# A change to a kernel

A Trainium2 kernel in raw Bass. Each change is traced through the code before it is run; then its result is given, and at the end why.

## The inputs

From the reference program:

~~~python
D_MODEL = 1024
BATCH = 1
SEQ = 512
DEPTH = 1
MLA_HEADS = 8
MLA_NOPE = 64
MLA_ROPE = 32
MLA_QK = MLA_NOPE + MLA_ROPE
MLA_V = 64
MLA_W = MLA_HEADS * MLA_V
MLA_Q_RANK = 256
MLA_KV_RANK = 128
ROPE_THETA = 10000.0
Q_BLOCK = 128
RWKV_HEADS = 8
RWKV_N = 64
RWKV_W = RWKV_HEADS * RWKV_N
DECAY_LORA = 64
AAA_LORA = 64
GATE_LORA = 128
MIX_W = MLA_W + RWKV_W
MLA_IN = MLA_Q_RANK + MLA_KV_RANK + MLA_ROPE
RWKV_IN = 3 * RWKV_W + DECAY_LORA + AAA_LORA + GATE_LORA
IN_W = MLA_IN + RWKV_IN
N_GROUPS = 4
EXPERTS_PER_GROUP = 8
N_EXPERTS = N_GROUPS * EXPERTS_PER_GROUP
TOP_K = 2
D_EXPERT = 256
NORM_EPS = 1e-6
LNX_EPS = 64e-5
DEPTH_2 = 2
DA_HEADS = 4
DA_QK_DIM = 64
DA_V_DIM = 2 * DA_QK_DIM
RET_HEADS = 4
RET_QK_DIM = 64
RET_V_DIM = 64
RET_CHUNK = 128
SC_WIDTH = 256
SC_GROUPS = 4
CONV_W = 3
D_FF = 2816
REL_BUCKETS = 32
REL_MAX_DIST = 128
EPS = 1e-6
N_BRANCH = 3
DA_QK_W = DA_HEADS * 2 * DA_QK_DIM
DA_V_W = DA_HEADS * DA_V_DIM
RET_QK_W = RET_HEADS * RET_QK_DIM
def setup_inputs(seed=0):
    out = dict(first_inputs(seed))
    for name, value in second_inputs(seed + 1).items():
        if name != "x":
            out[name + "_2"] = value
    return out
def setup_inputs(seed=0):
    import zlib
    import numpy as np
    out = dict(_drawn_inputs(seed))
    spreads = {}
    factors = {'g_cq': 2.941,
     'rw_w2': 2.778,
     'rw_k_k': 4.054,
     'rw_k_a': 4.206,
     'rw_lnx_g': 3.236,
     'rw_lnx_b': 3.528,
     'b_group': 4.934,
     'b_expert': 3.555,
     'b_gate_2': 8.0,
     'da_q_norm_g_2': 8.0,
     'da_k_norm_g_2': 8.0,
     'da_lambda_2': 3.966,
     'da_subln_g_2': 5.196,
     'ret_norm_g_2': 7.346,
     'sc_conv_b_2': 8.0,
     'ffn_conv_b_2': 8.0}
    for name, (base, spread) in spreads.items():
        noise = np.random.default_rng([zlib.crc32(name.encode()), seed]).standard_normal(out[name].shape)
        drawn = base * np.exp(spread * noise) if base else spread * noise
        out[name] = __import__('jax').numpy.asarray(drawn.astype(out[name].dtype))
    for name, factor in factors.items():
        out[name] = (out[name] * factor).astype(out[name].dtype)
    return out
~~~

## The kernel

This version passes the check below. Parts that the changes do not touch are left out, as marked.

~~~python
import itertools
from contextlib import ExitStack
import numpy as np
import concourse.bass as bass
from concourse import mybir
F32 = mybir.dt.float32
F32R = mybir.dt.float32r
I32 = mybir.dt.int32
ALU = mybir.AluOpType
ACT = mybir.ActivationFunctionType
AX = mybir.AxisListType
P = 128
T = 512
NT = T // P
D = 1024
KD = D // P
EPS = 1e-6
NEG = -1.0e30
HM, NOPE, ROPE = 8, 64, 32
QK = NOPE + ROPE
QR, KVR = 256, 128
HR, RN = 8, 64
RW = HR * RN
LNX_EPS = 64e-5
CH = 64
NCH = T // CH
EXP_NEG_HALF = 0.6065306597126334
NG, EG, NE, DE = 4, 8, 32, 256
CAP = 64
NPAIR = NE // 2
ROWS = NE * CAP
RM = 12
RF = 6
L2 = 2
DH, DQ, DV = 4, 64, 128
RH, RQ = 4, 64
SCW = 256
DFF = 2816
KF = DFF // P
R = 6
ARENA = 55 * 512 + 4
TPS = 8
SMALL_PAD = 144
MATRIX_COLS = [("ident", 128), ("ones", 128), ("blk64", 128)]
TABLE_COLS = [("perm64", 128), ("ret_decay", 4 * 512), ("ret_cos", 512), ("ret_sin", 512)]
CONST_COLS = MATRIX_COLS + TABLE_COLS
MASKS = ["upper", "upper_eq", "lower", "lev1", "lev1T", "lev2", "lev4", "lev8", "lev16", "lev32", "eye"]
EARLY_COLS = [("perm96", 128)] + [(name, 64) for name in MASKS] + [
    ("causal", 512), ("scan_keep", 512), ("inv_freq", 1), ("iota32", 32), ("iota4", 4), ("spare_row", 8), ("row_index", NPAIR), ("row_names", P), ("filling", 124)]
P1_COLS = [("g_mix", 8), ("g_cq", 2), ("g_ckv", 1), ("g_qn", 1), ("g_kn", 1), ("g_mla_out", 4),
           ("mu", 14), ("w0", 4), ("a0", 4), ("k_k", 4), ("k_a", 4), ("r_k", 4), ("lnx_g", 4),
           ("lnx_b", 4), ("g_ffn", 8), ("b_route", 36), ("w_route", 8 * 36)]
W1_COLS = [("uq", 2 * 768), ("uk", 512), ("uv", 512), ("w2a2", 512), ("g2", 512)]
P2_COLS = [("g_mix", 8), ("b_gate", 24), ("gq", 1), ("gk", 1), ("subln", 1), ("retg", 1), ("scw", 6),
           ("scb", 2), ("g_ffn", 8), ("fcw", 66), ("fcb", 22), ("lam_init", 1), ("one_minus", 1),
           ("lam", 256)]
def offsets(cols):
    at, out = 0, {}
    for name, n in cols:
        out[name] = (at, n)
        at += n
    return out, at
# ... lines 63 to 70 stand in the diff
BIAS_BESIDE = (10, 11, 12, 13)
THIRD_SLOT_BEHIND = 4
SPLIT_FROM, SPLIT_SETS = 6, 3
def split_slot(s):
    return 2 * (s % SPLIT_SETS)
def loads_before(g):
    return g // R + 1 - (2 if g >= SPLIT_FROM else 0)
def ends_pair(unit):
    return unit[0] % 2 == 1 and unit[1] == NT - 1
LEVELS = (2, 4, 8, 16, 32)
PRODUCTS = {"abT": ("AT", "BT"), "ab": ("BT", "AT"), "ak": ("KT", "AT"), "br": ("BT", "RT"), "kr": ("KT", "RT")}
LATENT = {0: (0, 1, 2, 3), 1: (4, 5), 2: (6,), 3: (7,)}
WITH_LATENT = {6: 5, 7: 6}
def latent_pieces(c):
    for m in LATENT[c]:
        last = WITH_LATENT.get(m, 4)
        yield "latent", m, (0, 1)
        yield "latent", m, tuple(range(2, last))
def rwkv_prepare(c):
    piece, land = latent_pieces(c), iter(LATENT[c])
    parts = ["rows", "latent", "decay", "latent", "mix", "root", "factors", "landed", "late", "first", "second", "masks",
             ("cross", 2), "others", ("grow", 2), "hats", "bonus", "turned", "keyed"]
    if c == 0:
        parts = ["rows", "decay", "latent", "latent", "mix", "latent", "latent", "root", "landed", "latent", "latent", "factors", "landed",
                 "late", "first", "second", "landed", "masks", ("cross", 2), "others", ("grow", 2), "hats", "bonus", "turned",
                 "latent", "latent", "keyed"]
    for lev in LEVELS[1:]:
        parts += [("cross", lev), ("grow", lev)]
        if lev == 4 and c == 0:
            parts += ["landed"]
        if lev == 4 and c == 1:
            parts[-1:] = ["latent", ("grow", 4), "latent"]
        if lev == 8 and c == 1:
            parts[-1:] = ["landed", ("grow", 8)]
    for part in parts + ["read"]:
        if part == "latent":
            yield next(piece)
        elif part == "landed":
            yield part, next(land), 0
        else:
            yield (part[0], c, part[1]) if part[0] in ("cross", "grow") else (part, c, 0)
def rwkv_scan(c):
    for n in range(NCH):
        yield "step", c, n
        yield "state", c, n
    for part in ("mean", "spread", "output"):
        yield part, c, 0
STEPS_BEHIND = ["rows", "decay", "mix", "root", "factors", "late", ("grow", 2), "bonus", "turned", "keyed", ("cross", 4), ("grow", 4),
                ("cross", 8), ("grow", 8), ("cross", 16), ("grow", 16)]
NORM_BEHIND = {("cross", 32): ("mean",), ("grow", 32): ("spread",), "read": ("output",)}
EARLY_PIECES = [(m, k, x) for m in range(8) for k in range(WITH_LATENT.get(m, 4), 7) for x in range(2)]
EARLY_PIECES[4:8] = EARLY_PIECES[6:8] + EARLY_PIECES[4:6]
EARLY_AFTER = {("grow", 3, 32): 2, ("spread", 2, 0): 2, ("read", 3, 0): 2, ("state", 3, NCH - 1): 2, ("mean", 3, 0): 4}
EARLY_AFTER.update({(part, 3, n): 1 for part in ("step", "state") for n in range(NCH - 1)})
EARLY_AFTER["step", 3, NCH - 1] = 1
EARLY_AFTER["step", 3, 0] = EARLY_AFTER["state", 3, 1] = 2
def rwkv_order():
    pieces = iter(EARLY_PIECES)
    def early(segment):
        yield segment
        for _ in range(EARLY_AFTER.get(segment, 0)):
            m, k, x = next(pieces)
            yield "early", m, (k, x)
    yield from rwkv_prepare(0)
    for c in range(3):
        scan = rwkv_scan(c)
        for segment in rwkv_prepare(c + 1):
            yield from early(segment)
            part = (segment[0], segment[2]) if segment[0] in ("cross", "grow") else segment[0]
            for _ in range(STEPS_BEHIND.count(part)):
                yield from early(next(scan))
            for _ in NORM_BEHIND.get(part, ()):
                yield from early(next(scan))
    for segment in rwkv_scan(3):
        if segment[0] == "output":
            for m, k, x in pieces:
                yield "early", m, (k, x)
        yield from early(segment)
def rwkv_jobs(part, c, n):
    if part == "early":
        return [f"wq{c}"] if n == (WITH_LATENT.get(c, 4), 0) else []
# ... lines 152 to 161 left out
def job_names():
    a = ["win0", "ssq1"]
    a += [f"win{m}" for m in range(1, 4)]
    a += ["cqss", "ckvss", "win4", "win5"]
    a += [f"vm{i}" for i in range(NT)] + ["krp"]
    for h in range(HM):
        a += [f"q{h}", f"k{h}"] + ([f"win{6 + h}"] if h < WIN_BESIDE_HEADS else []) + [f"qss{h}", f"kss{h}", f"qp{h}"]
    units = [(h, i) for h in range(HM) for i in range(NT)]
    for n in range(len(units) + AHEAD + 1):
        if n < len(units):
            a.append("ms%d_%d" % units[n])
        if n in WIN_BESIDE_UNITS and WIN_BESIDE_UNITS[n][1][0] == 0:
            a.append(f"win{WIN_BESIDE_UNITS[n][0]}")
# ... lines 175 to 198 left out
    for n in range(len(dunits)):
# ... lines 200 to 204 left out
        l += AMID.get(n, [])
# ... lines 206 to 215 left out
def build(nc, ts_, out):
    jobs = job_names()
    JOB = {name: (sec, n) for sec, names in jobs.items() for n, name in enumerate(names)}
# ... lines 219 to 226 left out
    last_user = {"A": [f"win{m}" for m in range(18)] + [f"wo{m}" for m in range(8)],
# ... lines 228 to 250 left out
    with ExitStack() as ctx:
# ... lines 252 to 274 left out
        with nc.sbuf_tensor("arena", [P, ARENA], F32) as arena:
# ... lines 276 to 314 left out
        class Engine:
# ... lines 316 to 329 left out
            def taken(self, job):
                b, n = self.use(job)
                return FREE[JOB[job][0]][b], n + 1 + (JOB[job][0] == "F")
# ... lines 333 to 345 left out
            def tells(self, name):
                posts[name] = posts.get(name, 0) + 1
# ... lines 348 to 357 left out
        V, S, G = nc.vector, nc.scalar, nc.gpsimd
# ... lines 359 to 379 left out
        def log_of(sc, o, ps, eps, scale=1.0):
# ... lines 381 to 403 left out
        W = {n: arena[:, m0 + 512 * i:m0 + 512 * (i + 1)] for i, n in enumerate(names)}
        for i, n in enumerate(("ST", "US")):
# ... lines 406 to 408 left out
        W.update(YB=W["GS"], MT=W["LW"], TT=W["A"], TKA=W["KK"], KH=W["KK"], KT=W["KP"], BT=W["B"], XX=W["SQ"], MK=W["RS"],
                 BH=W["ENL"], AT=W["ELX"])
# ... lines 411 to 437 left out
        def latent_half(pe, m, ks):
            w = out_weights(pe, m)
            if ks[0] == 0:
# ... lines 441 to 443 left out
            for k in ks:
                if k >= 4:
                    pe.e.wait_ge(*pe.nth("rw_out", k - 3))
                i = mm(bank_of(f"wp{m}")[:, :], w[:, k, :], H[:, k, :], start=k == 0, stop=k == WITH_LATENT.get(m, 4) - 1)
            if ks[-1] == WITH_LATENT.get(m, 4) - 1:
                i.then_inc(pe.fills(f"wp{m}"), 1)
        def pe_A(pe):
            e = pe.e
            def project(m, ks=range(KD)):
                if m >= SPLIT_FROM:
                    return project_split(m, ks)
                if ks[0] == 0:
# ... lines 456 to 459 left out
                    if m >= 5:
                        pe.e.wait_ge(*pe.emptied(f"win{m}"))
                w = ring[:, m % R, :].rearrange("p (k n) -> p k n", k=TPS)
                ps = bank_of(f"win{m}")
                o = ps[64:96, :] if m == 3 else ps[:, :]
                for k in ks:
# ... lines 466 to 472 left out
                if ks[-1] == KD - 1:
                    i.then_inc(pe.fills(f"win{m}"), 1)
            def project_split(m, ks):
                r = split_slot(m)
                wh, wl = (ring_low[:, r + x, :].rearrange("p (k n) -> p k n", k=TPS) for x in (1, 0))
                if ks[0] == 0:
                    pe.e.wait_ge(*pe.nth("in_split", splits_before(m)))
                    pe.e.wait_ge(*pe.emptied(f"win{m}"))
                ps = bank_of(f"win{m}")
                for k in ks:
# ... lines 483 to 487 left out
                if ks[-1] == KD - 1:
                    i.then_inc(pe.fills(f"win{m}"), 1)
# ... lines 490 to 515 left out
            for h in range(HM):
# ... lines 517 to 524 left out
                if h < WIN_BESIDE_HEADS:
                    project(6 + h, range(0, 4))
                for j, x in enumerate("qk"):
# ... lines 528 to 532 left out
                if h < WIN_BESIDE_HEADS:
# ... lines 534 to 565 left out
            for n in range(len(units1) + AHEAD + 1):
                if n < len(units1):
                    scores(n)
                if n in WIN_BESIDE_UNITS:
                    project(*WIN_BESIDE_UNITS[n])
# ... lines 571 to 658 left out
        def rwkv_pe(pe, part, c, n):
# ... lines 660 to 728 left out
            elif part == "read":
# ... lines 730 to 733 left out
                for i_ in range(NT):
                    for hh in range(2):
                        for pp, tp in enumerate(halves_):
# ... lines 737 to 782 left out
            elif part == "early":
                m, (k, x) = c, n
                w = out_weights(pe, m)
                first = WITH_LATENT.get(m, 4)
# ... lines 787 to 794 left out
                pe.e.wait_ge(*pe.emptied(f"gm{c}"))
                pe.e.wait_ge(*pe.taken(f"cy{c}_{NCH - 1}"))
                mm(bank_of(f"gm{c}")[:, :], cc("blk64"), W["YS"], start=True, stop=True).then_inc(pe.fills(f"gm{c}"), 1)
            elif part == "spread":
                pe.e.wait_ge(*pe.emptied(f"gv{c}"))
                pe.e.wait_ge(*pe.nth("gnsq", c + 1))
                mm(bank_of(f"gv{c}")[:, :], cc("blk64"), W["GS"], start=True, stop=True).then_inc(pe.fills(f"gv{c}"), 1)
        def turn_feature(pe, c, x, src):
            pe.e.wait_ge(*pe.emptied(f"rt{c}_{x}"))
            ps = bank_of(f"rt{c}_{x}")
            for i_ in range(NT):
                i = nc.tensor.transpose(ps[:, i_ * P:(i_ + 1) * P], src[:, i_ * P:(i_ + 1) * P], ident)
            i.then_inc(pe.fills(f"rt{c}_{x}"), 1)
        def block_products(ps, left, right):
            for hh in range(2):
                for i_ in range(NT):
                    for tp in halves_:
                        i = mm(ps[tp, blk(hh, i_)], left[tp, blk(hh, i_)], right[tp, blk(hh, i_)], start=True, stop=True)
            return i
        def act_A(sc):
            e = sc.e
            for c in range(KD):
                if c % 2 == 0:
                    e.wait_ge(x_quarter[c // 2], 16 if c else 32)
                act_(Q1[:, c, :], X[:, c, :], ACT.Square).then_inc(sc.tells("sq1"), 1)
            log_exp_tables()
            sc.e.wait_ge(*sc.filled("ssq1"))
            ps = bank_of("ssq1")
            sc.e.wait_ge(*sc.nth("columns", 3))
            log_of(sc, TM[:, 5, :], ps[:, :], EPS, 1.0 / D)
            sc.e.wait_ge(sc.chain, sc.n)
            inverse_root(TM[:, 5, :]).then_inc(sc.takes("ssq1"), 1)
            for m in range(3):
                sc.e.wait_ge(*sc.taken(f"win{m}"))
                act_(TM[:, m, :], CQ[:, m, :], ACT.Square).then_inc(sc.tells("cqsq"), 1)
            for n, o in enumerate((COS, SIN)):
                sc.e.wait_ge(*sc.nth("angles", n + 1))
                act_(o[0:QK, 0, :], o[0:QK, 0, :], ACT.Sin).then_inc(sc.tells("sines"), 1)
            log_exp_tables()
            def feature_out(m):
                sc.e.wait_ge(*sc.filled(f"win{m}"))
                ps = bank_of(f"win{m}")
                act_(RAW[:, {4: 12, 5: 13}.get(m, m - 6), 1:513], ps[:, :], ACT.Copy).then_inc(sc.takes(f"win{m}"), 1)
            for j, (x, n, k) in enumerate((("cqss", QR, 3), ("ckvss", KVR, 4))):
                sc.e.wait_ge(*sc.filled(x))
                ps = bank_of(x)
                log_of(sc, TM[:, k, :], ps[:, :], EPS, 1.0 / n)
                sc.e.wait_ge(sc.chain, sc.n)
                inverse_root(TM[:, k, :]).then_inc(sc.takes(x), 1)
            feature_out(4)
            feature_out(5)
            for i_ in range(NT):
                sc.e.wait_ge(*sc.filled(f"vm{i_}"))
                ps = bank_of(f"vm{i_}")
                act_(VT1[:, i_, :], ps[:, :], ACT.Copy).then_inc(sc.takes(f"vm{i_}"), 1)
            for h in range(HM):
                for j, x in enumerate("qk"):
                    sc.e.wait_ge(*sc.taken(f"{x}{h}"))
                    if h:
                        sc.e.wait_ge(*sc.filled(f"{x}ss{h - 1}"))
                    w = QK if x == "q" else NOPE
                    act_(TM[0:w, j, :], (Q1 if x == "q" else K1)[0:w, h, :], ACT.Square).then_inc(sc.tells("qksq"), 1)
                for j, x in enumerate("qk"):
                    sc.e.wait_ge(*sc.filled(f"{x}ss{h}"))
                    ps = bank_of(f"{x}ss{h}")
                    if h:
                        sc.e.wait_ge(*sc.nth("qkn", 3 * h - 2 + 2 * j))
                    log_of(sc, TM[0:QK, 2 + j, :], ps[0:QK, :], EPS, 1.0 / QK)
                    sc.e.wait_ge(sc.chain, sc.n)
                    inverse_root(TM[0:QK, 2 + j, :]).then_inc(sc.takes(f"{x}ss{h}"), 1)
                if h < WIN_BESIDE_HEADS:
                    feature_out(6 + h)
            for n, (h, i_) in enumerate(units1):
                sc.e.wait_ge(*sc.nth("mmax", n + 1))
                w = (i_ + 1) * P
                s = SU[n % 4][:, 0:w]
                act_(s, s, ACT.Exp, bias=unit_col("neg", n), accum=unit_col("sum", n)).then_inc(sc.tells("mexp"), 1)
                if n >= AHEAD:
                    mla_turned(sc, n - AHEAD)
                if n in WIN_BESIDE_UNITS and WIN_BESIDE_UNITS[n][1][-1] == KD - 1:
                    feature_out(WIN_BESIDE_UNITS[n][0])
                if n % 2 == 0 and SHIFT_ORDER[n // 2] is not None:
                    c, done = SHIFT_ORDER[n // 2], n // 2 - SHIFT_ORDER[:n // 2].count(None)
                    if done > 1:
                        sc.e.wait_ge(*sc.nth("shifted", done - 1))
                    act_(TM[:, c % 2, :], RAW[:, c, 0:512], ACT.Identity, scale=par(p1, A1, "mu", c)).then_inc(sc.tells("weighted"), 1)
            for n in range(len(units1) - AHEAD, len(units1)):
                mla_turned(sc, n)
            for c in range(4):
                sc.e.wait_ge(*sc.taken(f"mo{c}"))
                act_(TM[:, c, :], OM[c], ACT.Square).then_inc(sc.tells("mosq"), 1)
            sc.e.wait_ge(*sc.filled("moss"))
            ps = bank_of("moss")
            log_of(sc, TM[:, 4, :], ps[:, :], EPS, 1.0 / 512)
            sc.e.wait_ge(sc.chain, sc.n)
            inverse_root(TM[:, 4, :]).then_inc(sc.takes("moss"), 1)
            sc.e.wait_ge(*sc.nth("shifted", 14))
            act_(RAW[0:64, 12, 1:513], RAW[0:64, 12, 1:513], ACT.Tanh).then_inc(sc.tells("wa_in"), 1)
            act_(RAW[:, 13, 1:513], RAW[:, 13, 1:513], ACT.Tanh, scale=0.5).then_inc(sc.tells("wa_in"), 1)
            for part, c, n in rwkv_order():
                rwkv_act(sc, part, c, n)
            def scaled(c):
                act_(H[:, c, :], X[:, c, :], ACT.Identity, scale=par(p1, A1, "g_ffn", c)).then_inc(sc.tells("h2"), 1)
            for c in range(KD):
                sc.e.wait_ge(*sc.taken(f"wo{c}"))
                act_(SQ2[:, c, :] if c else R2, X[:, c, :], ACT.Square).then_inc(sc.tells("sq2"), 1)
                if c < 4:
                    scaled(c)
            for c in range(4, KD):
                scaled(c)
            sc.e.wait_ge(*sc.filled("tsum"))
            log_of(sc, ROOT_T, bank_of("tsum")[:, 0:NT], EPS, 1.0 / D)
            sc.e.wait_ge(sc.chain, sc.n)
            inverse_root(ROOT_T).then_inc(sc.takes("tsum"), 1)
            sc.e.wait_ge(*sc.taken("tsum"))
            rows_out(sc, 0)
            rows_out(sc, 1)
            sc.e.wait_ge(*sc.nth("gsub", 1))
            act_(RT("gexp"), RT("gsub"), ACT.Exp).then_inc(sc.tells("gexp"), 1)
            rows_out(sc, 2)
            sc.e.wait_ge(*sc.nth("vdiff", 1))
            act_(RT("e21"), RT("vdiff"), ACT.Exp).then_inc(sc.tells("e21"), 1)
            rows_out(sc, 3)
            sc.e.wait_ge(*sc.filled("px1"))
            act_(FIRST_ROWS[:, 512:1024], bank_of("px1")[:, :], ACT.Copy).then_inc(sc.takes("px1"), 1)
            sc.e.wait_ge(*sc.filled("ssq2"))
            log_of(sc, R2, bank_of("ssq2")[:, :], EPS, 1.0 / D)
            sc.e.wait_ge(sc.chain, sc.n)
            inverse_root(R2).then_inc(sc.takes("ssq2"), 1)
        def rows_out(sc, i_):
            for x in range(2):
                sc.e.wait_ge(*sc.filled(f"ht{i_}_{x}"))
                ps = bank_of(f"ht{i_}_{x}")
                act_(HT[:, i_, 512 * x:512 * x + 512], ps[:, :], ACT.Identity, scale=ROOT_T[:, i_:i_ + 1]).then_inc(sc.takes(f"ht{i_}_{x}"), 1)
        def mla_turned(sc, n):
            h, i_ = units1[n]
            sc.e.wait_ge(*sc.filled(f"mt{h}_{i_}"))
            ps = bank_of(f"mt{h}_{i_}")
            if i_ == 0 and h >= 2:
                sc.e.wait_ge(*sc.filled(f"mo{(h - 2) // 2}"))
            o = PTs[h % 2][:, 0:i_ + 1, i_ * P:(i_ + 1) * P]
            act_(o, ps[:, 0:(i_ + 1) * P].rearrange("p (n w) -> p n w", n=i_ + 1), ACT.Copy).then_inc(sc.takes(f"mt{h}_{i_}"), 1)
        def rwkv_act(sc, part, c, n):
            q = c % 2
            if part == "rows":
                if c == 0:
                    sc.e.wait_ge(*sc.nth("mla_out", 4))
                    sc.e.wait_ge(*sc.nth("columns", 5))
                sc.e.wait_ge(*sc.filled(f"ru{c}"))
                act_(W["LW"], bank_of(f"ru{c}")[:, :], ACT.Tanh, bias=small[:, 8 + c:9 + c], scale=0.5).then_inc(sc.takes(f"ru{c}"), 1)
                sc.e.wait_ge(*sc.filled(f"ra{c}"))
                act_(W["A"], bank_of(f"ra{c}")[:, :], ACT.Tanh, bias=small[:, 12 + c:13 + c], scale=0.5).then_inc(sc.takes(f"ra{c}"), 1)
                sc.e.wait_ge(*sc.nth("kk0", c + 1))
                act_(W["SQ"], W["KK"], ACT.Square).then_inc(sc.tells("kksq"), 1)
            elif part == "decay":
                log_exp_tables()
                sc.e.wait_ge(*sc.filled(f"rkk{c}"))
                log_of(sc, W["RS"], bank_of(f"rkk{c}")[:, :], 1e-12)
                sc.e.wait_ge(sc.chain, sc.n)
                inverse_root(W["RS"]).then_inc(sc.takes(f"rkk{c}"), 1)
                sc.e.wait_ge(*sc.nth("scan", 2 * c + 1))
                act_(W["EL"], W["L"], ACT.Exp).then_inc(sc.chained(), 1)
                act_(W["ENL"], W["L"], ACT.Exp, scale=-1.0).then_inc(sc.chained(), 1)
                sc.e.wait_ge(*sc.nth("scan", 2 * c + 2))
                act_(W["ELX"], W["ELX"], ACT.Exp).then_inc(sc.tells("explog"), 1)
            elif part == "bonus":
# ... lines 961 to 1001 left out
        def dve_A(dv):
            e = dv.e
            for i, v in enumerate((EPS, 1e-12, LNX_EPS)):
# ... lines 1005 to 1015 left out
            def latent_out(m):
                dv.e.wait_ge(*dv.filled(f"win{m}"))
                dv.e.wait_ge(*dv.taken("ssq1"))
                tt(CQ[:, m, :], bank_of(f"win{m}")[:, :], TM[:, 5, :], ALU.mult).then_inc(dv.takes(f"win{m}"), 1)
# ... lines 1020 to 1046 left out
            for x, ks, t, g in (("cqss", (0, 1), 3, "g_cq"), ("ckvss", (2,), 4, "g_ckv")):
                dv.e.wait_ge(*dv.taken(x))
                for k in ks:
# ... lines 1050 to 1079 left out
            for n in range(len(units1)):
# ... lines 1081 to 1083 left out
                if n % 2 and SHIFT_ORDER[n // 2] is not None:
                    c = SHIFT_ORDER[n // 2]
                    dv.e.wait_ge(*dv.taken(f"win{ {12: 4, 13: 5}.get(c, c + 6)}"))
# ... lines 1087 to 1563 left out
        def split_input_weights(po, m):
            r = split_slot(m)
            po.e.wait_ge(win_full[m % SPLIT_SETS], 16 * (m // SPLIT_SETS - 1))
            po.e.wait_ge(*po.filled(f"win{m - 3 if m >= SPLIT_FROM + 3 else r + 1}"))
            G.tensor_copy(ring_low[:, r + 1, :], ring[:, r, :]).then_inc(po.chained(), 1); po.e.wait_ge(po.chain, po.n)
            G.tensor_tensor(ring_low[:, r, :], ring[:, r, :], ring_low[:, r + 1, :].bitcast(F32), ALU.subtract).then_inc(po.tells("in_split"), 1)
        def pool_all(po):
# ... lines 1571 to 1575 left out
            po.e.wait_ge(*po.filled(f"win{SPLIT_FROM - 1}"))
# ... lines 1577 to 1628 left out
        def pe_F(pe):
# ... lines 1630 to 1632 left out
            with pe.e.Fori(0, NE) as l:
                pe.l = l
                for s, (x, k) in enumerate((("g", 0), ("u", 0), ("g", 1), ("u", 1))):
# ... lines 1636 to 1761 left out
        def pe_L(pe):
            pe.sec = "L"
            e = pe.e
            for l in range(L2):
# ... lines 1766 to 1804 left out
                def product(job, wh, wl, ks, parts_of, ready=None):
                    for k in ks:
# ... lines 1807 to 1809 left out
                        mm(bank_of(job)[:, :], wh[:, k, :], high, start=k == ks[0], stop=False)
                        mm(bank_of(job)[:, :], wh[:, k, :], low, start=False, stop=False)
                        i = mm(bank_of(job)[:, :], wl[:, k, :], high, start=False, stop=k == ks[-1])
# ... lines 1813 to 1817 left out
                def steps(job, wh, wl, ks, first=False):
                    ps = bank_of(job)
                    for k in ks:
# ... lines 1821 to 1825 left out
                    if ks[-1] == KD - 1:
# ... lines 1827 to 1830 left out
                for h in range(DH):
                    for j, x in enumerate("qk"):
# ... lines 1833 to 1867 left out
                for n, (h, i_) in enumerate(dunits):
# ... lines 1869 to 1884 left out
                    for job in AMID.get(n, []):
# ... lines 1886 to 1966 left out
        def act_L(sc):
# ... lines 1968 to 1984 left out
            for l in range(L2):
# ... lines 1986 to 2026 left out
                for h in range(DH):
                    for j, x in enumerate("qk"):
# ... lines 2029 to 2031 left out
                for h in range(DH):
                    for j, x in enumerate("qk"):
# ... lines 2034 to 2036 left out
                    for j, x in enumerate("qk"):
# ... lines 2038 to 2051 left out
                for n, (h, i_) in enumerate(dunits):
# ... lines 2053 to 2150 left out
        def dve_L(dv):
# ... lines 2152 to 2173 left out
            for l in range(L2):
# ... lines 2175 to 2244 left out
                for n, (h, i_) in enumerate(dunits):
# ... lines 2246 to 2261 left out
                    for job in AMID.get(n - 1, []):
# ... lines 2263 to 2402 left out
        def sp_all(sp):
# ... lines 2404 to 2426 left out
            for s in range(n_in + R):
                if s < SPLIT_FROM or s >= n_in:
                    if s >= n_in:
                        sp.e.wait_ge(*sp.filled(f"win{n_in - 3 + (s - n_in) // 2}"))
# ... lines 2431 to 2434 left out
                else:
                    r = split_slot(s)
                    sp.e.wait_ge(*sp.filled(f"win{s - 3 if s >= SPLIT_FROM + 3 else r}"))
# ... lines 2438 to 2545 left out
        for n, per in PER.items():
            assert posts.get(n, 0) in (per, L2 * per) or n in ("x_ready", "w_high", "w_split", "Lsq", "Lhh", "Lsum", "Lh"), (n, posts.get(n), per)
# ... lines 2548 to 2602 left out
def kernel(**a):
# ... lines 2604 to 2624 left out
    win = np.concatenate([w[:, 0:QR + KVR], kr, feat[:, 3 * RW:3 * RW + P], feat[:, 3 * RW + P:], feat[:, 0:3 * RW]], 1)
    stream = [tiled(win), tiled(a["w_o"][0])]
# ... lines 2627 to 2691 left out
~~~

## The check

Each version is built for the chip and then run in the instruction-level simulator with its race detector on. The run must end, and the outputs must be finite and agree with the reference within bounds. A version can fail by a data race, a semaphore race, a deadlock, NaN or inf, wrong values, a read of memory that it has not written, or a refusal by the build. The simulator fills memory that was never written with NaN and refuses most reads of bytes that still belong to an earlier tile.

## Change 1, to the kernel above

~~~diff
--- before.py
+++ after.py
@@ -63,8 +63,8 @@
 AMID = {8: ["rqp0"], 10: ["rqp1"], 11: ["rkp0"], 12: ["rkp1"]}
 NORM_AT = {1: (1, 0), 2: (1, 1), 4: (2, 0), 5: (2, 1), 6: (3, 0), 7: (3, 1)}
 HALVES = [f"{x}{c}" for x in ("rgt", "scb", "scc", "scx") for c in range(2)]
-WIN_BESIDE_HEADS = 6
-WIN_BESIDE_UNITS = {5 * j + i: (12 + j, ks) for j in range(6) for i, ks in enumerate((range(0, 3), range(3, 6), range(6, 8)))}
+WIN_BESIDE_HEADS = 4
+WIN_BESIDE_UNITS = {4 * j + i: (10 + j, ks) for j in range(8) for i, ks in enumerate((range(0, 3), range(3, 6), range(6, 8)))}
 SHIFT_ORDER = [0, 1, 2, 3, 4, 5, 12, 13, 6, 7, 8, 9, None, 10, None, 11]
 AHEAD = 2
 BANKS = {"A": 8, "M": 8, "B": 8, "L": 8, "F": 6}
~~~

### Trace

1. Hunk inventory.
- `WIN_BESIDE_HEADS` 6→4: win6..win9 stay beside the heads; `feature_out(6 + h)` now runs only for h 0..3.
- `WIN_BESIDE_UNITS` now has keys 4j+i, j 0..7, covering win10..win17. It moves PE projections, their PSUM jobs, ACT's `feature_out` writes to RAW rows 4..11, and the job order. `SHIFT_ORDER` is unchanged.

2. Is each projection made once? win0..5 come earlier, win6..9 beside heads, and win10..17 in units. For j=0 the keys are 0,1,2 with k ranges 0-3, 3-6, 6-8; for j=4 they are 16,17,18; for j=7 they are 28,29,30. Both the PE loop and `job_names` run to `len(units) + AHEAD + 1` = 35 trips. ACT's loop runs n=0..31 and so reaches 30. All 18 are produced and evacuated, and the win order is unchanged.

3. Does the job list match PE order? `job_names` appends `ms`, then `win` when `ks[0] == 0`; PE issues `scores(n)`, then `project(...)`. They agree. The span is still three units per win. With one ms and one mt per unit plus an occasional mo or similar job, fewer than eight jobs seem to start before the last piece at n+2, but the exact names in lines 175-198 are left out. The printed lines give no bank fault. Each group opens with `start` in its own bank after `emptied`.

4. Ring and splits: can the weight stream block? Slots come from `split_slot(m)`, and reloads wait for `filled(win{s-3})`. Both follow m, not n. The split for win m waits for win m-3, already issued earlier in PE order. No cycle is visible.

5. Does a consumer precede its producer? A win's last piece is at n=4j+2: win10 at 2, win11 at 6, win12 at 10, win13 at 14, win14 at 18, win15 at 22, win16 at 26, win17 at 30. `SHIFT_ORDER` reads on ACT at even n:
- c=4 at 8, c=5 at 10;
- c=6 at 16, c=7 at 18, c=8 at 20;
- c=9 (win15) at 22, c=10 (win16) at 26, c=11 (win17) at 30.
In program order each `feature_out` comes no later than its read, but three coincide with it. DVE's odd trips 23, 27, 31 wait `taken` on win15, 16, 17, signalled by ACT in trips 22, 26, 30. ACT there needs `mmax` 23, 27, 31, posted by DVE in its trips 22, 26, 30. So no deadlock follows.

6. Trip n=22 on ACT in detail. `feature_out(15)` waits `filled("win15")` and issues `act_(RAW[:, 9, 1:513], ps[:, :], ACT.Copy)`, incrementing takes(win15). The next block has n//2=11, c=9, done=11. It waits `nth("shifted", 10)` and then issues `act_(TM[:, 1, :], RAW[:, 9, 0:512], ACT.Identity, ...)`. RAW columns 1..511 are written by one ACTIVATE and read by the very next. Does any wait cover the first one's completion?

7. The tenth shift is `SHIFT_ORDER[9]` = 7, whose DVE wait is for win13. It says nothing of win15. `taken("win15")` is awaited by DVE only for its own shift at n=23, which is later. ACT itself never waits on it. The `mt` wait in `mla_turned` stands before `feature_out`, so it cannot order the write either.

8. Does ACT's queue order suffice? ACT is a strict FIFO in issue, but the Trainium skill's Vector engine page reports a same-engine read-after-write without a semaphore being stale, and includes a ScalarE accumulator output read by its next op; a semaphore removes it. The kernel itself follows this rule: `log_of` is followed by `sc.e.wait_ge(sc.chain, sc.n)`, and `inverse_root(ROOT_T)` by `wait_ge(*sc.taken("tsum"))` before `rows_out`. So the pair is unordered.

9. How did the old schedule order it? win15 finished at n=17 and was read at 22; win16 at 22, read at 26; win17 at 27, read at 30. In those gaps PE reuses the bank after `emptied`, and ACT waits on a later fill or on DVE work behind it, which can carry the completion back. The new gaps are zero at 22, 26 and 30, so no such chain can fit. c=8 has a gap of only two trips (18 to 20); whether it is covered depends on omitted DVE lines.

10. Weighing: no build check, hang or bank clash is found. The RAW row 9 write and read at n=22 are adjacent on ACT with no completion wait, on every schedule, repeated at 26 and 30. Values might even come out right in simulation, but the race detector is on. The forecast is a data race in RAW on ScalarE.

Verdict before the run: it fails with a data race (chance of passing: 9 in 100).

### Result

The version failed with a data race.

~~~text
RaceCondition: Single-core race (core 0)
READ(arena) without proper synchronization with prior op WRITE(arena) which is Activation instruction #142, but this READ is only synchronized with Activation instructions through #137.
Prior Instruction I-13565 : ACT Activation wait:S[bank_full0]>=14 out=[dt.float32@arena_set+4645:[[28164, 128], [1, 512]]] in=[dt.float32@bank0_set:[[512, 128], [1, 512]], 0, 1, 0] func=ActivationFunctionType.Copy  update:S[bank_free0]++1
Current Instruction I-13567 : ACT Activation wait:S[shifted]>=10 out=[dt.float32@arena_set+24128:[[28164, 128], [1, 512]]] in=[dt.float32@arena_set+4644:[[28164, 128], [1, 512]], 0, dt.float32@early_set+2195:[[6144, 128], [1, 1]], 0] func=ActivationFunctionType.Identity  update:S[weighted]++1
~~~

## Trying a fix

Step 6 found this: I-13565 is `feature_out(15)`, Activation #142; I-13567, waiting for `shifted` 10, is its RAW row 9 read, synchronized only through #137. The read needs win15's completion; n=26 and n=30 need win16's and win17's. DVE's `taken` wait supplies the form.

~~~diff
--- before.py
+++ after.py
@@ -878,4 +878,5 @@
                     if done > 1:
                         sc.e.wait_ge(*sc.nth("shifted", done - 1))
+                    sc.e.wait_ge(*sc.taken(f"win{ {12: 4, 13: 5}.get(c, c + 6)}"))
                     act_(TM[:, c % 2, :], RAW[:, c, 0:512], ACT.Identity, scale=par(p1, A1, "mu", c)).then_inc(sc.tells("weighted"), 1)
             for n in range(len(units1) - AHEAD, len(units1)):
~~~

Each weighted read now waits for its own row's copy, issued earlier on ACT, so the wait cannot deadlock. A later increment of that `bank_free` semaphore should follow the bank's refill behind `emptied`, hence the counted one. No increment or job is added. Row 8's two-trip gap is covered as well. The remaining risk is a second fault after n=22, in left-out users of the moved projections; it looks small. Chance of passing: 85 in 100.

The patched version passed the check.

The run confirms the repair in the simulator; it was not run on a chip. The new wait cures all three coinciding pairs. On the other eleven shifts it likely repeats an order that was already carried, though that rests partly on left-out DVE lines. DVE's own reader already waits on `taken`; the printed lines show no other place to mend.

## Why change 1 failed

The rule comes from the message, and the Trainium skill's Vector engine page supports it: a same-engine read-after-write on ScalarE or VectorE, with no explicit drain between, needs a semaphore wait. A wait covers the write only if the count it needs can be reached only after that write has completed. `nth("shifted", 10)` belongs to c=7, weighted on ACT at n=18, and says nothing of a copy issued four trips later. Before the change win15 ended at n=17, so that count likely carried its copy back. For win16 and win17 other waits, such as `mmax`, likely did so; the DVE lines are left out. The page's ScalarE measurement is of an accumulator output used as `scale`; its stale copy of a tile's tail was measured on VectorE. The run shows the race in the simulator, not wrong values on a chip.

The trace in hindsight. The forecast was right. Steps 6 and 7 decided it: they name the pair at n=22 with c=9, and the insufficient `nth("shifted", 10)`.

Step 4 is false in part: "The split for win m waits for win m-3" holds only for win8 and later input tiles, and "reloads wait for `filled(win{s-3})`" only for win9 and later input tiles. Splits 6, 7, 8 wait for win1, win3, win5, and loads 6, 7, 8 wait for win0, win2, win4. The conclusion survives.

Step 3's "fewer than eight jobs seem to start" and step 9's account of the old chain rested on left-out lines. Step 9 left win14 open (written at 18, read at 20). The report names the later n=22 pair first, so the earlier one was likely covered; the patched version waits for it in any case.

To carry over. When a schedule table moves a producer later, compare each write's new trip with its same-engine read, and check that an explicit drain of that engine stands between them, or that some wait after the write, at the read or earlier on that engine, needs a count that can be reached only once the write has completed, directly or through another engine. Program order alone is not enough.
